# A change to a kernel

A Trainium2 kernel in Tile for eight cores. Each change is traced through the code before it is run; then its result is given, and at the end why.

## The inputs

From the reference program:

~~~python
D_MODEL = 1024
BATCH = 1
SEQ = 1024
DEPTH = 1
ATT_GROUPS = ((128, 1), (512, 4), (2048, 16))
ATT_HEADS_PER_GROUP = 4
ATT_HEADS = ATT_HEADS_PER_GROUP * len(ATT_GROUPS)
ATT_HEAD_DIM = 128
ATT_BLOCK = 128
ATT_W = ATT_HEADS * ATT_HEAD_DIM
ATT_OUT_W = ATT_HEADS_PER_GROUP * ATT_HEAD_DIM
RET_HEADS = 4
RET_QK_DIM = D_MODEL // RET_HEADS
RET_V_DIM = 2 * D_MODEL // RET_HEADS
RET_QK_W = RET_HEADS * RET_QK_DIM
RET_V_W = RET_HEADS * RET_V_DIM
RET_CHUNK = 128
D_FF = 4 * D_MODEL
IN_SPLITS = (ATT_W, ATT_W, ATT_W, RET_QK_W, RET_QK_W, RET_V_W, RET_V_W, D_MODEL, D_MODEL)
IN_W = sum(IN_SPLITS)
EPS = 1e-6
kernel_name = 'hybrid_dilated_attention_retention_block'
_drawn_inputs = setup_float32
def setup_float32(seed: int = 0) -> dict:
    key = jax.random.key(0)
    ks = jax.random.split(key, 14)
    def nrm(k, shape, scale):
        return scale * jax.random.normal(k, shape, jnp.float32)
    return {
        'x': nrm(ks[0], (BATCH, SEQ, D_MODEL), 1.0),
        'norm1_g': 1.0 + nrm(ks[1], (DEPTH, D_MODEL), 0.02),
        'w_in': nrm(ks[2], (DEPTH, D_MODEL, IN_W), D_MODEL ** -0.5),
        'q_norm_g': 1.0 + nrm(ks[3], (DEPTH, ATT_HEADS, ATT_HEAD_DIM), 0.02),
        'k_norm_g': 1.0 + nrm(ks[4], (DEPTH, ATT_HEADS, ATT_HEAD_DIM), 0.02),
        'ret_gn_g': 1.0 + nrm(ks[5], (DEPTH, RET_V_W), 0.02),
        'ret_gn_b': nrm(ks[6], (DEPTH, RET_V_W), 0.02),
        'w_proj_a': nrm(ks[7], (DEPTH, ATT_OUT_W, D_MODEL), ATT_OUT_W ** -0.5),
        'w_proj_b': nrm(ks[8], (DEPTH, RET_V_W, D_MODEL), RET_V_W ** -0.5),
        'w_out': nrm(ks[9], (DEPTH, D_MODEL, D_MODEL), D_MODEL ** -0.5),
        'norm2_g': 1.0 + nrm(ks[10], (DEPTH, D_MODEL), 0.02),
        'w_up': nrm(ks[11], (DEPTH, D_MODEL, D_FF), D_MODEL ** -0.5),
        'w_down': nrm(ks[12], (DEPTH, D_FF, D_MODEL), D_FF ** -0.5),
    }
def setup_float32(seed=0):
    import zlib
    import numpy as np
    out = dict(_drawn_inputs(seed))
    spreads = {}
    factors = {'norm1_g': 3.518,
     'q_norm_g': 8.0,
     'k_norm_g': 8.0,
     'ret_gn_g': 8.0,
     'ret_gn_b': 8.0,
     'norm2_g': 11.417}
    for name, (base, spread) in spreads.items():
        noise = np.random.default_rng([zlib.crc32(name.encode()), seed]).standard_normal(out[name].shape)
        drawn = base * np.exp(spread * noise) if base else spread * noise
        out[name] = jnp.asarray(drawn.astype(out[name].dtype))
    for name, factor in factors.items():
        out[name] = (out[name] * factor).astype(out[name].dtype)
    return out
def setup_inputs():
    return {k: jnp.asarray(v).astype(jnp.bfloat16) for k, v in setup_float32(0).items()}
~~~

## The kernel

This version passes the check below.

~~~python
import numpy as np
import ml_dtypes
import concourse.bass as bass
from concourse import mybir
BF = mybir.dt.bfloat16
F32 = mybir.dt.float32
ALU = mybir.AluOpType
ACT = mybir.ActivationFunctionType
EPS = 1e-6
P = 128
NEG = -1.0e30
MANUAL = {mybir.EngineType.PE}
LNEXP = "natural_log_exp_and_others"
GROUPS = [list(range(8))]
def input_shard_spec():
    return {}
def _att_bias():
    i = np.arange(128)[:, None].astype(np.float64)
    j = np.arange(128)[None, :].astype(np.float64)
    out = np.zeros((4, 128, 3, 256), np.float32)
    for p in range(4):
        for g, dil in enumerate((1, 4, 16)):
            slope = 2.0 ** (-8.0 * (g * 4 + p + 1) / 12.0)
            for kb in range(2):
                d = i - j + (128 if kb == 0 else 0)
                if g < 2:
                    ok = (d >= 0) & (d <= 128)
                    b = -slope * d * dil
                else:
                    ok = (d >= 0) & (d % 4 == 0)
                    b = -slope * d * 4
                out[p, :, g, kb * 128:(kb + 1) * 128] = np.where(ok, b, NEG)
    return out.reshape(4, 128, 768)
def _ret_table():
    b = np.arange(128)[:, None].astype(np.float64)
    c = np.arange(1024)[None, :].astype(np.float64)
    out = np.zeros((4, 128, 1024), np.float64)
    for p in range(4):
        lg = np.log(1.0 - 2.0 ** (-5.0 - p))
        d = c - b
        out[p] = np.where(d >= 0, np.exp(lg * np.maximum(d, 0.0)), 0.0) / 16.0
    return out.astype(ml_dtypes.bfloat16)
def _consts():
    eye = np.eye(128, dtype=np.float32)
    E = np.zeros((128, 4, 224), np.float32)
    for r in range(4):
        for i in range(r, 128, 4):
            E[i, r, 96 + (i - r) // 4] = 1.0
    H = np.zeros((128, 516), np.float32)
    for l in range(128):
        H[l, 4 * l + 3] = 1.0
    return np.concatenate([eye, E.reshape(128, 896), H], axis=1).astype(ml_dtypes.bfloat16)
def kernel(tc, ins, outs):
    nc = tc.nc
    out = outs[0]
    x = ins["x"][0]
    w_in = ins["w_in"][0].rearrange("(k p) c -> p k c", p=P)
    wproja = ins["w_proj_a"][0].rearrange("(k p) c -> p k c", p=P)
    wprojb = ins["w_proj_b"][0].rearrange("(k p) c -> p k c", p=P)
    wout_d = ins["w_out"][0].rearrange("(k p) c -> p k c", p=P)
    wup_d = ins["w_up"][0].rearrange("(k p) c -> p k c", p=P)
    wdn_d = ins["w_down"][0].rearrange("(k p) c -> p k c", p=P)
    c_bias = nc.inline_tensor(_att_bias(), name="c_bias")
    c_ret = nc.inline_tensor(_ret_table(), name="c_ret")
    c_mat = nc.inline_tensor(_consts(), name="c_mat")
    pid = nc.partition_id()
    spid = nc.sync.partition_id()
    pair = nc.sync.snap(spid // 2, min_val=0, max_val=3)
    vec, act, pe, pool, sp = nc.vector, nc.scalar, nc.tensor, nc.gpsimd, nc.sync
    def bank(ps, tag, dtype=F32, name=None):
        n = 512 if dtype == F32 else 1024
        return ps.tile([P, n], dtype, tag=tag, name=name or tag)
    with tc.sbuf_pool(name="base", bufs=1, side="left") as base, \
            tc.sbuf_pool(name="wlate", bufs=1, side="left") as wl:
        ident = base.tile([P, 128], BF, name="ident")
        ones = base.tile([P, 128], BF, name="ones")
        sr = base.tile([P, 16, 512], BF, name="sr")
        send = sr[:, 0:8, :]
        recv = sr[:, 8:16, :]
        gat = sr[:].rearrange("p (r a) f -> p r (a f)", a=2)
        x_own = base.tile([P, 1024], BF, name="x_own")
        xT_own = base.tile([P, 8, 128], BF, name="xT_own")
        xg_own = base.tile([P, 8, 128], BF, name="xg_own")
        rB_own = base.tile([P, 128], F32, name="rB_own")
        prow = base.tile([8, 128], BF, name="prow")
        pcol = base.tile([P, 8], F32, name="pcol")
        gBT = base.tile([P, 8, 128], BF, name="gBT")
        g2T = base.tile([P, 8, 128], BF, name="g2T")
        xt = [recv[:, 2 * t:2 * t + 2, :].rearrange("p a b -> p (a b)") if t < 4
              else send[:, 2 * (t - 4):2 * (t - 4) + 2, :].rearrange("p a b -> p (a b)") for t in range(8)]
        act.dma_start(out=ident[:], in_=c_mat[:, 0:128])
        for t in range(4):
            (sp if t % 2 == 0 else act).dma_start(out=xt[t], in_=x[t * P:(t + 1) * P, :])
        def load_x1():
            for t in range(4, 8):
                sp.dma_start(out=xt[t], in_=x[t * P:(t + 1) * P, :])
        pool.dma_start(out=prow[0:8, :], in_=ins["norm1_g"][0].rearrange("(k p) -> k p", p=P))
        vec.memset(ones[:], 1.0)
        act.preload_act_table_set(LNEXP)
        wout = wl.tile([P, 8, 1024], BF, name="wout")
        XT = wl.tile([P, 16, 512], BF, name="XT")
        W3 = wl.tile([P, 24, 512], BF, name="W3")
        wup0 = wl.tile([P, 8, 512], BF, name="wup0")
        wup = [wup0[:], W3[:, 0:8, :], W3[:, 8:16, :], W3[:, 16:24, :], XT[:, 0:8, :], XT[:, 8:16, :]]
        xT = XT[:].rearrange("p (k a) b -> p k (a b)", a=2)
        def w3(a, b, k):
            return W3[:, a:b, :].rearrange("p a b -> p (a b)").rearrange("p (k c) -> p k c", k=k)
        def load_up(i):
            sp.dma_start(out=wup[i], in_=wup_d[:, :, i * 512:(i + 1) * 512])
        right = tc.sbuf_pool(name="wproj", bufs=1, side="right")
        wp = right.__enter__()
        wpa = wp.tile([P, 4, 1024], BF, name="wpa")
        wpb = wp.tile([P, 16, 1024], BF, name="wpb")
        wgb = wp.tile([P, 8, 1024], BF, name="wgb")
        def prefetch():
            sp.dma_start(out=wgb[:], in_=w_in[:, :, 11776:12800])
            sp.dma_start(out=wpa[:], in_=wproja)
            sp.dma_start(out=wpb[:, 0:8, :], in_=wprojb[:, 0:8, :])
            sp.dma_start(out=wpb[:, 8:16, :], in_=wprojb[:, 8:16, :])
            sp.dma_start(out=wout[:], in_=wout_d)
            load_up(0)
        lnexp_after, pre_silu = [], []
        def nosync(later, earlier):
            tc.add_manual_dep(later.ins, earlier.ins.name,
                              mybir.DependencyInfo(mybir.DependencyClass.NoSync, mybir.DependencyReason.DATA), reason="table order")
        def rsqrt(dst, src, bias=0.0):
            a = act.activation(out=dst, in_=src, func=ACT.Ln, bias=bias)
            e = act.activation(out=dst, in_=dst, func=ACT.Exp, scale=-0.5)
            pre_silu.append(e)
            for p_ in lnexp_after:
                nosync(a, p_)
        def x_prep(ps, tag, ss, t, junk):
            tp = bank(ps, tag, BF)
            for k in range(8):
                pe.transpose(tp[:, k * 128:(k + 1) * 128], xt[t][:, k * 128:(k + 1) * 128], ident[:])
            vec.tensor_tensor(out=xT[:, :, t * 128:(t + 1) * 128],
                              in0=tp[:].rearrange("p (k t) -> p k t", k=8), in1=gBT[:], op=ALU.mult)
            act.activation(out=junk, in_=xt[t], func=ACT.Square, accum_out=ss[:, t:t + 1])
        def drive(units, *steps):
            for u in units:
                u()
                for g in steps:
                    next(g, None)
        def drain(g):
            for _ in g:
                pass
        def g_prep(ps, tag):
            tp = bank(ps, tag, BF)
            pe.transpose(tp[:, 0:8], prow[0:8, :], ident[0:8, 0:8])
            vec.tensor_copy(out=pcol[:, 0:8], in_=tp[:, 0:8])
            vec.tensor_copy(out=gBT[:], in_=pcol[:, 0:8].unsqueeze(2).to_broadcast([P, 8, 128]))
        def own_prep(ar, ps, tag):
            tp0 = bank(ps, tag, BF)
            pe.transpose(tp0[:, 0:8], prow2[0:8, :], ident[0:8, 0:8])
            g2c = ar.tile([P, 8], F32, name="g2c")
            vec.tensor_copy(out=g2c[:], in_=tp0[:, 0:8])
            pool.tensor_copy(out=g2T[:], in_=g2c[:].unsqueeze(2).to_broadcast([P, 8, 128]))
            tp = bank(ps, tag, BF)
            for k in range(8):
                pe.transpose(tp[:, k * 128:(k + 1) * 128], x_own[:, k * 128:(k + 1) * 128], ident[:])
            vec.tensor_copy(out=xT_own[:].rearrange("p k t -> p (k t)"), in_=tp[:])
            pool.tensor_tensor(out=xg_own[:], in0=xT_own[:], in1=gBT[:], op=ALU.mult)
            so = ar.tile([P, 1], F32, name="so")
            act.activation(out=x_own[:], in_=x_own[:], func=ACT.Square, accum_out=so[:])
            mo = ar.tile([P, 1], F32, name="mo")
            vec.tensor_scalar(out=mo[:], in0=so[:], scalar1=1.0 / 1024, scalar2=EPS, op0=ALU.mult, op1=ALU.add)
            ro = ar.tile([P, 1], F32, name="ro")
            rsqrt(ro[:], mo[:])
            rb = ar.tile([P, 128], BF, name="rbo", bufs=1)
            vec.tensor_scalar(out=rb[:], in0=ones[:], scalar1=ro[:], scalar2=None, op0=ALU.mult)
            rp = bank(ps, tag)
            pe.matmul(rp[:, 0:128], lhsT=rb[:], rhs=ident[:], start=True, stop=True)
            vec.tensor_copy(out=rB_own[:], in_=rp[:, 0:128])
        prow2 = base.tile([8, 128], BF, name="prow2")
        qrow = base.tile([6, 128], BF, name="qrow")
        def common_loads():
            pool.dma_start(out=prow2[:], in_=ins["norm2_g"][0].rearrange("(k p) -> k p", p=P))
            sp.dma_start(out=x_own[:], in_=x[bass.ds(spid * P, P), :])
        def retention():
            with tc.sbuf_pool(name="ret", bufs=1, side="left") as ar, \
                    tc.sbuf_pool(name="rwork", bufs=2, side="left") as wk_, \
                    tc.psum_pool(name="rps", bufs=1) as ps:
                ss = ar.tile([P, 8], F32, name="ss")
                wq, wk, wv, wg = w3(0, 4, 8), w3(4, 8, 8), W3[:, 8:16, :], W3[:, 16:24, :]
                rt = ar.tile([P, 1024], BF, name="rt")
                gnG = ar.tile([P, 512], BF, name="gnG")
                gnB = ar.tile([P, 512], BF, name="gnB")
                sp.dma_start(out=wq, in_=w_in[:, :, bass.ds(pair * 256 + 4608, 256)])
                sp.dma_start(out=wk, in_=w_in[:, :, bass.ds(pair * 256 + 5632, 256)])
                sp.dma_start(out=wv, in_=w_in[:, :, bass.ds(pair * 512 + 6656, 512)])
                sp.dma_start(out=wg, in_=w_in[:, :, bass.ds(pair * 512 + 8704, 512)])
                load_x1()
                sp.dma_start(out=rt[:], in_=c_ret[bass.ds(pair, 1), :, :].rearrange("a p c -> (a p) c"))
                sp.dma_start(out=gnG[:], in_=ins["ret_gn_g"][0:1, bass.ds(pair * 512, 512)].to_broadcast([P, 512]))
                sp.dma_start(out=gnB[:], in_=ins["ret_gn_b"][0:1, bass.ds(pair * 512, 512)].to_broadcast([P, 512]))
                common_loads()
                prefetch()
                qT = ar.tile([P, 2, 1024], BF, name="qT")
                kT = ar.tile([P, 2, 1024], BF, name="kT")
                v = ar.tile([P, 8, 512], BF, name="v")
                sgt = ar.tile([P, 8, 512], BF, name="sgt")
                G2 = ar.tile([P, 8, 512], BF, name="G2")
                mse = ar.tile([P, 8], F32, name="mse")
                r2 = ar.tile([P, 8], F32, name="r2")
                r1 = ar.tile([P, 8], F32, name="r1")
                epsr = ar.tile([P, 8], F32, name="epsr")
                sT = [ar.tile([P, (8 - j) * 128], BF, name=f"sT{j}") for j in range(8)]
                class PS:
                    def tile(self, shape, dtype, tag=None, name=None):
                        return ps.tile(shape, dtype, tag=tag, name=name, bufs={"tp": 2, "mm": 4, "o": 2}[tag])
                psx = PS()
                sched = tc.manual_schedule(engines=MANUAL)
                sched.__enter__()
                g_prep(psx, "tp")
                def stats(h):
                    s = slice(4 * h, 4 * h + 4)
                    vec.tensor_scalar(out=mse[:, s], in0=ss[:, s], scalar1=1.0 / 1024, scalar2=EPS, op0=ALU.mult, op1=ALU.add)
                    vec.reciprocal(out=r2[:, s], in_=mse[:, s])
                    rsqrt(r1[:, s], mse[:, s])
                    vec.tensor_scalar(out=epsr[:, s], in0=mse[:, s], scalar1=EPS, scalar2=None, op0=ALU.mult)
                def proj_T(dst, w, h, d):
                    pt = bank(psx, "mm")
                    for k in range(8):
                        pe.matmul(pt[:], lhsT=w[:, k, d * 128:(d + 1) * 128], rhs=xT[:, k, h * 512:(h + 1) * 512],
                                  start=(k == 0), stop=(k == 7))
                    act.copy(out=dst[:, d, h * 512:(h + 1) * 512], in_=pt[:])
                def proj_v(t):
                    pt = bank(psx, "mm")
                    for k in range(8):
                        pe.matmul(pt[:], lhsT=xT[:, k, t * 128:(t + 1) * 128], rhs=wv[:, k, :],
                                  start=(k == 0), stop=(k == 7))
                    act.activation(out=v[:, t, :], in_=pt[:], func=ACT.Copy, scale=r2[:, t:t + 1])
                silus = []
                def proj_g(t):
                    pt = bank(psx, "mm")
                    for k in range(8):
                        pe.matmul(pt[:], lhsT=xT[:, k, t * 128:(t + 1) * 128], rhs=wg[:, k, :],
                                  start=(k == 0), stop=(k == 7))
                    sl = act.activation(out=sgt[:, t, :], in_=pt[:], func=ACT.Silu, scale=r1[:, t:t + 1])
                    silus.append(sl)
                    for p_ in pre_silu:
                        nosync(sl, p_)
                    pool.tensor_tensor(out=G2[:, t, :], in0=sgt[:, t, :], in1=gnB[:], op=ALU.mult)
                    pool.tensor_tensor(out=sgt[:, t, :], in0=sgt[:, t, :], in1=gnG[:], op=ALU.mult)
                def qk(h, j):
                    q0 = max(j, 4 * h) * 128
                    n = (h + 1) * 512 - q0
                    pt = bank(psx, "mm")
                    for d in range(2):
                        pe.matmul(pt[:, 0:n], lhsT=kT[:, d, j * 128:(j + 1) * 128], rhs=qT[:, d, q0:q0 + n],
                                  start=(d == 0), stop=(d == 1))
                    o = q0 - j * 128
                    vec.tensor_tensor(out=sT[j][:, o:o + n], in0=pt[:, 0:n], in1=rt[:, o:o + n], op=ALU.mult)
                def av(i):
                    o = bank(psx, "o")
                    for j in range(i + 1):
                        pe.matmul(o[:], lhsT=sT[j][:, (i - j) * 128:(i - j + 1) * 128], rhs=v[:, j, :],
                                  start=(j == 0), stop=(j == i))
                    st = wk_.tile([P, 6], F32, tag="st", name="st")
                    mv = wk_.tile([P, 2], F32, tag="mv", name="mv")
                    rs = wk_.tile([P, 1], F32, tag="rs", name="rs")
                    nm = wk_.tile([P, 1], F32, tag="nm", name="nm")
                    vec.bn_stats(out=st[:], in_=o[:])
                    vec.bn_aggr(out=mv[:], in_=st[:])
                    rsqrt(rs[:], mv[:, 1:2], epsr[:, i:i + 1])
                    vec.tensor_scalar(out=nm[:], in0=mv[:, 0:1], scalar1=rs[:], scalar2=-1.0, op0=ALU.mult, op1=ALU.mult)
                    nr = wk_.tile([P, 512], BF, tag="nr", name="nr")
                    act.activation(out=nr[:], in_=o[:], func=ACT.Identity, bias=nm[:], scale=rs[:])
                    t1 = wk_.tile([P, 512], BF, tag="t1", name="t1")
                    vec.tensor_tensor(out=t1[:], in0=nr[:], in1=sgt[:, i, :], op=ALU.mult)
                    t2 = wk_.tile([P, 512], BF, tag="t2", name="t2")
                    vec.tensor_tensor(out=t2[:], in0=t1[:], in1=G2[:, i, :], op=ALU.add)
                    def fin():
                        tp = bank(psx, "tp", BF)
                        for c in range(4):
                            pe.transpose(tp[:, c * 128:(c + 1) * 128], t2[:, c * 128:(c + 1) * 128], ident[:])
                        act.copy(out=send[:, i, :], in_=tp[:, 0:512])
                    return fin
                def avs(chunks):
                    f = None
                    for i in chunks:
                        n = av(i)
                        yield
                        if f:
                            f()
                        f = n
                    yield
                    f()
                def junk():
                    return wk_.tile([P, 1024], BF, tag="junk", name="junk")[:]
                def xp(t):
                    x_prep(psx, "tp", ss, t, junk())
                for t in range(4):
                    xp(t)
                drive([lambda d=d: proj_T(qT, wq, 0, d) for d in range(2)])
                stats(0)
                drive([lambda d=d: proj_T(kT, wk, 0, d) for d in range(2)] + [lambda t=t: proj_v(t) for t in range(4)])
                for t in range(4, 8):
                    xp(t)
                qk(0, 0)
                qk(0, 1)
                qk(0, 2)
                qk(0, 3)
                drive([lambda d=d: proj_T(qT, wq, 1, d) for d in range(2)])
                stats(1)
                own_prep(wk_, psx, "tp")
                drive([lambda t=t: proj_g(t) for t in range(8)])
                load_up(3)
                pre = act.preload_act_table_set(LNEXP)
                for si in silus:
                    nosync(pre, si)
                lnexp_after.append(pre)
                g = avs(range(4))
                drive([lambda d=d: proj_T(kT, wk, 1, d) for d in range(2)], g)
                load_up(1)
                def v_qk(t):
                    proj_v(t)
                    qk(1, 2 * t - 8)
                    qk(1, 2 * t - 7)
                drive([lambda t=t: v_qk(t) for t in range(4, 8)], g)
                drain(g)
                for i in (2, 4, 5):
                    load_up(i)
                drain(avs(range(4, 8)))
                lnexp_after.clear()
                sched.__exit__(None, None, None)
        def attention():
            with tc.sbuf_pool(name="att", bufs=1, side="left") as ar, \
                    tc.sbuf_pool(name="awork", bufs=2, side="left") as wk_, \
                    tc.psum_pool(name="aps", bufs=1) as ps:
                ss = ar.tile([P, 8], F32, name="ss")
                wqk = [w3(2 * n, 2 * n + 2, 8) for n in range(6)]
                wv = w3(12, 18, 8).rearrange("p k (g c) -> p k g c", g=3)
                wga = w3(18, 22, 8)
                bias = ar.tile([P, 3, 256], F32, name="bias")
                cm = ar.tile([P, 1412], BF, name="cm")
                for m, nm in ((0, "q_norm_g"), (1, "k_norm_g")):
                    sp.dma_start(out=qrow[3 * m:3 * m + 3, :],
                                 in_=ins[nm][0].rearrange("(g h) d -> g h d", h=4)[:, bass.ds(pair, 1), :].rearrange("g h d -> (g h) d"))
                for g in range(3):
                    for m in range(2):
                        sp.dma_start(out=wqk[2 * g + m], in_=w_in[:, :, bass.ds(pair * 128 + (m * 1536 + g * 512), 128)])
                load_x1()
                sp.dma_start(out=cm[:], in_=c_mat[:, 128:1540])
                for g in range(3):
                    sp.dma_start(out=wv[:, :, g, :], in_=w_in[:, :, bass.ds(pair * 128 + (3072 + g * 512), 128)])
                sp.dma_start(out=bias[:].rearrange("p g c -> p (g c)"), in_=c_bias[bass.ds(pair, 1), :, :].rearrange("a p c -> (a p) c"))
                sp.dma_start(out=wga, in_=w_in[:, :, bass.ds(pair * 256 + 10752, 256)])
                common_loads()
                prefetch()
                E = cm[:, 0:896].rearrange("p (r c) -> p r c", r=4)
                H = cm[:, 896:1412]
                qT = [ar.tile([P, 1024], BF, name=f"qT{g}") for g in range(3)]
                kT = [ar.tile([P, 1024], BF, name=f"kT{g}") for g in range(3)]
                va = ar.tile([P, 8, 128], BF, name="va")
                vb = ar.tile([P, 8, 256], BF, name="vb")
                mse = ar.tile([P, 8], F32, name="mse")
                r1 = ar.tile([P, 8], F32, name="r1")
                epsr = ar.tile([P, 8], F32, name="epsr")
                hilo = ar.tile([P, 8, 2], BF, name="hilo")
                rS = ar.tile([P, 8], F32, name="rS")
                eB = ar.tile([P, 1024], BF, name="eB")
                rB = ar.tile([P, 1024], F32, name="rB")
                gqk = ar.tile([P, 6], F32, name="gqk")
                class PS:
                    def tile(self, shape, dtype, tag=None, name=None):
                        return ps.tile(shape, dtype, tag=tag, name=name, bufs={"g": 3, "mm": 3, "o": 1, "den": 1}[tag])
                psx = PS()
                sched = tc.manual_schedule(engines=MANUAL)
                sched.__enter__()
                g_prep(psx, "g")
                def stats(h):
                    s = slice(4 * h, 4 * h + 4)
                    vec.tensor_scalar(out=mse[:, s], in0=ss[:, s], scalar1=1.0 / 1024, scalar2=EPS, op0=ALU.mult, op1=ALU.add)
                    rsqrt(r1[:, s], mse[:, s])
                    vec.tensor_scalar(out=epsr[:, s], in0=mse[:, s], scalar1=EPS, scalar2=None, op0=ALU.mult)
                    vec.tensor_copy(out=hilo[:, s, 0], in_=r1[:, s])
                    vec.tensor_tensor(out=hilo[:, s, 1], in0=r1[:, s], in1=hilo[:, s, 0], op=ALU.subtract)
                    for src, dst in ((epsr, eB), (r1, rB)):
                        dg = wk_.tile([P, 4, 128], BF, tag="pB", name="dg")
                        vec.tensor_tensor(out=dg[:], in0=ident[:].unsqueeze(1).to_broadcast([P, 4, 128]),
                                          in1=src[:, s].unsqueeze(2).to_broadcast([P, 4, 128]), op=ALU.mult)
                        pb = bank(psx, "g")
                        pe.matmul(pb[:], lhsT=ones[:], rhs=dg[:].rearrange("p a b -> p (a b)"), start=True, stop=True)
                        act.copy(out=dst[:, h * 512:(h + 1) * 512], in_=pb[:])
                def stats_s(h):
                    s = slice(4 * h, 4 * h + 4)
                    pr = bank(psx, "g")
                    for r in range(4):
                        for j in range(4):
                            pe.matmul(pr[:, 2 * r:2 * r + 2], lhsT=E[:, r, 96 - 32 * j:224 - 32 * j], rhs=hilo[:, 4 * h + j, :],
                                      start=(j == 0), stop=(j == 3))
                    vec.tensor_reduce(out=rS[:, s], in_=pr[:, 0:8].rearrange("p (r t) -> p r t", t=2),
                                      axis=mybir.AxisListType.X, op=ALU.add)
                fins = []
                def proj_qk(h, g, m):
                    hs = slice(h * 512, (h + 1) * 512)
                    w = wqk[2 * g + m]
                    dst = (qT, kT)[m][g]
                    pt = bank(psx, "mm")
                    for k in range(8):
                        pe.matmul(pt[:], lhsT=w[:, k, :], rhs=xT[:, k, hs], start=(k == 0), stop=(k == 7))
                    sq = wk_.tile([P, 512], BF, tag="sq", name="sq")
                    act.activation(out=sq[:], in_=pt[:], func=ACT.Square)
                    vec.tensor_tensor(out=sq[:], in0=sq[:], in1=eB[:, hs], op=ALU.add)
                    def fin():
                        sp_ = bank(psx, "g")
                        pe.matmul(sp_[:], lhsT=ones[:], rhs=sq[:], start=True, stop=True)
                        rr = wk_.tile([P, 512], F32, tag="f", name="rr", bufs=3)
                        act.activation(out=rr[:], in_=sp_[:], func=ACT.Ln, scale=1.0 / 128)
                        act.activation(out=rr[:], in_=rr[:], func=ACT.Exp, scale=-0.5)
                        vec.scalar_tensor_tensor(out=dst[:, hs], in0=pt[:], scalar=gqk[:, 3 * m + g:3 * m + g + 1], in1=rr[:],
                                                 op0=ALU.mult, op1=ALU.mult)
                    fins.append(fin)
                    if len(fins) > 1:
                        fins.pop(0)()
                def tok_s(ap, h, r):
                    return ap[:, h * 512:(h + 1) * 512].rearrange("p (l r) -> p l r", r=4)[:, :, r]
                def proj_va(t):
                    pt = bank(psx, "mm")
                    for k in range(8):
                        pe.matmul(pt[:, 0:128], lhsT=xT[:, k, t * 128:(t + 1) * 128], rhs=wv[:, k, 0, :],
                                  start=(k == 0), stop=(k == 7))
                    act.activation(out=va[:, t, :], in_=pt[:, 0:128], func=ACT.Copy, scale=r1[:, t:t + 1])
                def proj_vb(t):
                    pt = bank(psx, "mm")
                    for k in range(8):
                        pe.matmul(pt[:, 0:256], lhsT=tok_s(xT[:, k, :], t // 4, t % 4), rhs=wv[:, k, 1:3, :].rearrange("p a b -> p (a b)"),
                                  start=(k == 0), stop=(k == 7))
                    act.activation(out=vb[:, t, :], in_=pt[:, 0:256], func=ACT.Copy, scale=rS[:, t:t + 1])
                def soft(h):
                    mA = wk_.tile([P, 4], BF, tag="mA", name="mA")
                    mB = wk_.tile([P, 4], BF, tag="mB", name="mB")
                    sA, sB = [], []
                    for u in range(4):
                        c = 4 * h + u
                        nA = 128 if c == 0 else 256
                        k0 = 0 if c == 0 else (c - 1) * 128
                        pt = bank(psx, "g")
                        pe.matmul(pt[:, 0:nA], lhsT=qT[0][:, c * 128:(c + 1) * 128], rhs=kT[0][:, k0:k0 + nA], start=True, stop=True)
                        s = wk_.tile([P, 256], F32, tag=f"sA{u}", name="sA", bufs=1)
                        vec.tensor_tensor_reduce(out=s[:, 0:nA], in0=pt[:, 0:nA], in1=bias[:, 0, 256 - nA:256], scale=1.0, scalar=NEG,
                                                 op0=ALU.add, op1=ALU.max, accum_out=mA[:, u:u + 1])
                        sA.append((s, nA))
                        nB = 128 * (h + 1)
                        pt = bank(psx, "g")
                        for g in (1, 2):
                            if h == 0:
                                keys = tok_s(kT[g], 0, u)
                            else:
                                keys = kT[g][:].rearrange("p (l r) -> p l r", r=4)[:, :, u]
                            pe.matmul(pt[:, (g - 1) * nB:g * nB], lhsT=tok_s(qT[g], h, u), rhs=keys, start=True, stop=True)
                        s = wk_.tile([P, 512], F32, tag=f"sB{u}", name="sB", bufs=1)
                        vec.tensor_tensor_reduce(out=s[:, 0:2 * nB].rearrange("p (g n) -> p g n", g=2),
                                                 in0=pt[:, 0:2 * nB].rearrange("p (g n) -> p g n", g=2),
                                                 in1=bias[:, 1:3, 256 - nB:256], scale=1.0, scalar=NEG,
                                                 op0=ALU.add, op1=ALU.max, accum_out=mB[:, u:u + 1])
                        sB.append((s, nB))
                        yield
                    pm = bank(psx, "g")
                    for r in range(4):
                        for j in range(4):
                            pe.matmul(pm[:, r:r + 1], lhsT=E[:, r, 96 - 32 * j:224 - 32 * j], rhs=mA[:, j:j + 1],
                                      start=(j == 0), stop=(j == 3))
                    for j in range(4):
                        for r in range(4):
                            o = 3 - r + 128 * j
                            pe.matmul(pm[:, 4 + j:5 + j], lhsT=H[:, o:o + 128], rhs=mB[:, r:r + 1],
                                      start=(r == 0), stop=(r == 3))
                    nM = wk_.tile([P, 8], F32, tag="nM", name="nM")
                    vec.tensor_tensor(out=nM[:, 0:4], in0=pm[:, 0:4], in1=mB[:], op=ALU.max)
                    vec.tensor_tensor(out=nM[:, 4:8], in0=pm[:, 4:8], in1=mA[:], op=ALU.max)
                    nN = wk_.tile([P, 8], F32, tag="nN", name="nN")
                    vec.tensor_scalar(out=nN[:], in0=nM[:], scalar1=-1.0, scalar2=None, op0=ALU.mult)
                    yield
                    oT = bank(psx, "o")
                    dn = bank(psx, "den")
                    pts = []
                    for u in range(4):
                        s, nA = sA[u]
                        pA = wk_.tile([P, 256], BF, tag="pA", name="pA")
                        act.activation(out=pA[:, 0:nA], in_=s[:, 0:nA], func=ACT.Exp, bias=nN[:, 4 + u:5 + u])
                        s, nB = sB[u]
                        pB = wk_.tile([P, 512], BF, tag="pB", name="pB")
                        act.activation(out=pB[:, 0:2 * nB], in_=s[:, 0:2 * nB], func=ACT.Exp, bias=nN[:, u:u + 1])
                        tp = bank(psx, "g", BF)
                        n = 0
                        for b in range(nA // 128):
                            pe.transpose(tp[:, n * 128:(n + 1) * 128], pA[:, b * 128:(b + 1) * 128], ident[:])
                            n += 1
                        for b in range(2 * nB // 128):
                            pe.transpose(tp[:, n * 128:(n + 1) * 128], pB[:, b * 128:(b + 1) * 128], ident[:])
                            n += 1
                        pT = wk_.tile([P, 768], BF, tag=f"pT{u}", name="pT", bufs=1)
                        vec.tensor_copy(out=pT[:, 0:n * 128], in_=tp[:, 0:n * 128])
                        pts.append((pT, nA // 128, nB // 128))
                        yield
                    for u in range(4):
                        pT, a, _ = pts[u]
                        c = 4 * h + u
                        for b in range(a):
                            kb = c - (a - 1) + b
                            for dst, lhs in ((oT, va[:, kb, :]), (dn, ones[:])):
                                pe.matmul(dst[:, u * 128:(u + 1) * 128], lhsT=lhs, rhs=pT[:, b * 128:(b + 1) * 128],
                                          start=(u == 0 and b == 0), stop=False, skip_group_check=True)
                    yield
                    for u in range(4):
                        pT, a, nb = pts[u]
                        for g in range(2):
                            for b in range(nb):
                                n = a + g * nb + b
                                kt = 4 * b + u if h == 1 else u
                                last = g == 1 and b == nb - 1
                                for dst, lhs in ((oT, vb[:, kt, g * 128:(g + 1) * 128]), (dn, ones[:])):
                                    pe.matmul(dst[:].rearrange("p (l r) -> p l r", r=4)[:, :, u], lhsT=lhs,
                                              rhs=pT[:, n * 128:(n + 1) * 128], start=False, stop=last, skip_group_check=True)
                        yield
                    rc = wk_.tile([P, 512], F32, tag="f", name="rc", bufs=3)
                    act.activation(out=rc[:], in_=dn[:], func=ACT.Ln)
                    act.activation(out=rc[:], in_=rc[:], func=ACT.Exp, scale=-1.0)
                    vec.tensor_tensor(out=send[:, 4 * h:4 * h + 4, 0:128], in0=oT[:].rearrange("p (s t) -> p s t", s=4),
                                      in1=rc[:].rearrange("p (s t) -> p s t", s=4), op=ALU.mult)
                def gate_a(h, j):
                    hs = slice(h * 512, (h + 1) * 512)
                    if True:
                        pt = bank(psx, "mm")
                        for k in range(8):
                            pe.matmul(pt[:], lhsT=wga[:, k, j * 128:(j + 1) * 128], rhs=xT[:, k, hs], start=(k == 0), stop=(k == 7))
                        z = wk_.tile([P, 512], F32, tag="f", name="z", bufs=3)
                        vec.tensor_tensor(out=z[:], in0=pt[:], in1=rB[:, hs], op=ALU.mult)
                        vec.tensor_scalar(out=z[:], in0=z[:], scalar1=-80.0, scalar2=None, op0=ALU.max)
                        act.activation(out=z[:], in_=z[:], func=ACT.Exp, scale=-1.0)
                        act.activation(out=z[:], in_=z[:], func=ACT.Ln, bias=1.0)
                        act.activation(out=send[:, 4 * h:4 * h + 4, 128 + 128 * j:256 + 128 * j],
                                       in_=z[:].rearrange("p (s t) -> p s t", s=4), func=ACT.Exp, scale=-1.0)
                def gq_prep():
                    tp = bank(psx, "g", BF)
                    pe.transpose(tp[:, 0:6], qrow[0:6, :], ident[0:6, 0:6])
                    vec.tensor_scalar(out=gqk[:, 0:3], in0=tp[:, 0:3], scalar1=128.0 ** -0.5, scalar2=None, op0=ALU.mult)
                    vec.tensor_copy(out=gqk[:, 3:6], in_=tp[:, 3:6])
                def xp(t):
                    x_prep(psx, "g", ss, t, wk_.tile([P, 1024], BF, tag="f", name="junk", bufs=3)[:])
                for t in range(4):
                    xp(t)
                gq_prep()
                stats(0)
                for n in range(6):
                    proj_qk(0, n // 2, n % 2)
                for t in range(4, 8):
                    xp(t)
                fins.pop(0)()
                pool.memset(send[:, :, 384:512], 0.0)
                stats_s(0)
                stats(1)
                g0 = soft(0)
                drive([lambda t=t: proj_vb(t) for t in range(4)] + [lambda t=t: proj_va(t) for t in range(4)], g0)
                stats_s(1)
                drive([lambda n=n: proj_qk(1, n // 2, n % 2) for n in range(6)], g0)
                drain(g0)
                fins.pop(0)()
                g1 = soft(1)
                drive([lambda t=t: proj_vb(t) for t in range(4, 8)] + [lambda t=t: proj_va(t) for t in range(4, 8)], g1)
                own_prep(wk_, psx, "g")
                drive([lambda n=n: gate_a(n // 2, n % 2) for n in range(4)], g1)
                for i in range(1, 6):
                    load_up(i)
                drain(g1)
                sched.__exit__(None, None, None)
        with tc.If(pid % 2 == 0) as cmp:
            retention()
        with cmp.Else():
            attention()
        with tc.sbuf_pool(name="post", bufs=1, side="left") as po, tc.psum_pool(name="tps", bufs=8) as tps:
            wup += [po.tile([P, 8, 512], BF, name=f"wup{i}")[:] for i in range(6, 8)]
            wd = [po.tile([P, 32, 512], BF, name="wd0")]
            with tc.manual_schedule(engines={mybir.EngineType.Pool}), \
                    tc.collective(replica_groups=GROUPS, shared_outs=[recv], sems=1) as cc:
                (rsem,) = cc.sems
                inc = cc.remote_dma_broadcast_einops(recv, send, remote_sem=rsem, rearrange="R p S f -> S p R f")
                cc.wait_inc(rsem, inc, acquire=[recv])
                for i in range(6, 8):
                    pool.dma_start(out=wup[i], in_=wup_d[:, :, i * 512:(i + 1) * 512])
                for i in range(2):
                    pool.dma_start(out=wd[0][:, 16 * i:16 * i + 16, :], in_=wdn_d[:, 16 * i:16 * i + 16, 0:512])
            def q4(ap):
                return ap.rearrange("p (c t) -> p c t", c=4)
            sgb = po.tile([P, 8, 128], BF, name="sgb")
            for hb in range(2):
                pt = bank(tps, "t")
                for c in range(4):
                    for k in range(8):
                        ct = 4 * hb + c
                        pe.matmul(pt[:, c * 128:(c + 1) * 128], lhsT=wgb[:, k, ct * 128:(ct + 1) * 128], rhs=xg_own[:, k, :],
                                  start=(k == 0), stop=(k == 7))
                z = po.tile([P, 4, 128], F32, tag="z", name="z")
                vec.tensor_tensor(out=z[:], in0=q4(pt[:]), in1=rB_own[:].unsqueeze(1).to_broadcast([P, 4, 128]), op=ALU.mult)
                act.activation(out=sgb[:, 4 * hb:4 * hb + 4, :], in_=z[:], func=ACT.Sigmoid)
            yT = po.tile([P, 8, 128], BF, name="yT")
            for hb in range(2):
                pA, pB = bank(tps, "t"), bank(tps, "t")
                for c in range(4):
                    ct = 4 * hb + c
                    for k in range(4):
                        pe.matmul(pA[:, c * 128:(c + 1) * 128], lhsT=wpa[:, k, ct * 128:(ct + 1) * 128], rhs=recv[:, 2 * k + 1, 0:128],
                                  start=(k == 0), stop=(k == 3))
                t1 = po.tile([P, 4, 128], F32, tag="y1", name="y1")
                for i in range(2):
                    vec.tensor_tensor(out=t1[:, 2 * i:2 * i + 2, :], in0=q4(pA[:])[:, 2 * i:2 * i + 2, :],
                                      in1=recv[:, 2 * (2 * hb + i) + 1, 128:384].rearrange("p (a b) -> p a b", a=2), op=ALU.mult)
                for c in range(4):
                    ct = 4 * hb + c
                    for k in range(16):
                        pe.matmul(pB[:, c * 128:(c + 1) * 128], lhsT=wpb[:, k, ct * 128:(ct + 1) * 128],
                                  rhs=recv[:, 2 * (k // 4), (k % 4) * 128:(k % 4 + 1) * 128], start=(k == 0), stop=(k == 15))
                t2 = po.tile([P, 4, 128], F32, tag="y2", name="y2")
                vec.tensor_tensor(out=t2[:], in0=q4(pB[:]), in1=sgb[:, 4 * hb:4 * hb + 4, :], op=ALU.mult)
                vec.tensor_tensor(out=yT[:, 4 * hb:4 * hb + 4, :], in0=t1[:], in1=t2[:], op=ALU.add)
            right.__exit__(None, None, None)
            with tc.sbuf_pool(name="late", bufs=1, side="right") as la:
                wd.append(la.tile([P, 32, 512], BF, name="wd1"))
                for i in range(2):
                    sp.dma_start(out=wd[1][:, 16 * i:16 * i + 16, :], in_=wdn_d[:, 16 * i:16 * i + 16, 512:1024])
                hT = la.tile([P, 32, 128], BF, name="hT")
                x2T = la.tile([P, 8, 128], BF, name="x2T")
                xg2 = la.tile([P, 8, 128], BF, name="xg2")
                xps = [bank(tps, "t"), bank(tps, "t")]
                for kh in range(2):
                    for hb in range(2):
                        for c in range(4):
                            ct = 4 * hb + c
                            for k in range(4 * kh, 4 * kh + 4):
                                pe.matmul(xps[hb][:, c * 128:(c + 1) * 128], lhsT=wout[:, k, ct * 128:(ct + 1) * 128], rhs=yT[:, k, :],
                                          start=(k == 0 and c == 0), stop=(k == 7), skip_group_check=True)
                for hb in range(2):
                    s = slice(4 * hb, 4 * hb + 4)
                    vec.tensor_tensor(out=x2T[:, s, :], in0=q4(xps[hb][:]), in1=xT_own[:, s, :], op=ALU.add)
                    vec.tensor_tensor(out=xg2[:, s, :], in0=x2T[:, s, :], in1=g2T[:, s, :], op=ALU.mult)
                o_sb = la.tile([P, 1024], BF, name="o_sb")
                x2 = la.tile([P, 1024], BF, name="x2")
                sq = la.tile([P, 8, 128], BF, name="sq2")
                rr = la.tile([P, 1], F32, name="rr2")
                mm = la.tile([P, 1], F32, name="mm2")
                act.activation(out=sq[:], in_=x2T[:], func=ACT.Square)
                for ub in range(8):
                    pt = bank(tps, "t")
                    for c in range(4):
                        f = 4 * ub + c
                        for k in range(8):
                            pe.matmul(pt[:, c * 128:(c + 1) * 128], lhsT=wup[f // 4][:, k, (f % 4) * 128:(f % 4 + 1) * 128], rhs=xg2[:, k, :],
                                      start=(k == 0), stop=(k == 7))
                    rl = la.tile([P, 512], F32, tag="rl", name="rl", bufs=2)
                    act.activation(out=rl[:], in_=pt[:], func=ACT.Relu)
                    vec.tensor_tensor(out=hT[:, 4 * ub:4 * ub + 4, :], in0=q4(pt[:]), in1=q4(rl[:]), op=ALU.mult)
                    if ub == 1:
                        p2 = bank(tps, "t")
                        for k in range(8):
                            pe.matmul(p2[:, 0:1], lhsT=sq[:, k, :], rhs=ones[:, 0:1], start=(k == 0), stop=(k == 7))
                        vec.tensor_scalar(out=mm[:], in0=p2[:, 0:1], scalar1=1.0 / 1024, scalar2=EPS, op0=ALU.mult, op1=ALU.add)
                        vec.reciprocal(out=rr[:], in_=mm[:])
                        p3 = bank(tps, "t", BF)
                        for k in range(8):
                            pe.transpose(p3[:, k * 128:(k + 1) * 128], x2T[:, k, :], ident[:])
                        act.copy(out=x2[:], in_=p3[:])
                with tc.collective(replica_groups=GROUPS, shared_outs=[gat], sems=5) as cc:
                    for n, (a, b) in enumerate(((0, 256), (256, 512), (512, 768), (768, 896), (896, 1024))):
                        pt = bank(tps, "t")
                        w = wd[a // 512]
                        for f in range(32):
                            pe.matmul(pt[:, 0:b - a], lhsT=hT[:, f, :], rhs=w[:, f, a % 512:a % 512 + b - a], start=(f == 0), stop=(f == 31))
                        vec.scalar_tensor_tensor(out=o_sb[:, a:b], in0=pt[:, 0:b - a], scalar=rr[:], in1=x2[:, a:b], op0=ALU.mult, op1=ALU.add)
                        inc = cc.remote_dma_broadcast_einops(gat[:, :, a:b], o_sb[:, a:b], remote_sem=cc.sems[n], repeat="R p f -> S p R f")
                        cc.wait_inc(cc.sems[n], inc, acquire=[gat[:, :, a:b]])
                        sp.dma_start(out=out[0].rearrange("(r p) f -> p r f", p=P)[:, :, a:b], in_=gat[:, :, a:b])
~~~

## The check

Each version is built for the chip and then run in the instruction-level simulator with its race detector on. The run must end, and the outputs must be finite and agree with the reference within bounds. A version can fail by a data race, a semaphore race, a deadlock, NaN or inf, wrong values, a read of memory that it has not written, or a refusal by the build. The simulator fills memory that was never written with NaN and refuses most reads of bytes that still belong to an earlier tile. Tile gives a tile its slot at its first write; tiles of one tag take their slots in the order in which the code first writes them, while other ready work may be reordered; a deadlock over slots is found when the kernel is built.

## Change 1, to the kernel above

~~~diff
--- before.py
+++ after.py
@@ -135,6 +135,7 @@
                 pe.transpose(tp[:, k * 128:(k + 1) * 128], xt[t][:, k * 128:(k + 1) * 128], ident[:])
             vec.tensor_tensor(out=xT[:, :, t * 128:(t + 1) * 128],
                               in0=tp[:].rearrange("p (k t) -> p k t", k=8), in1=gBT[:], op=ALU.mult)
+        def x_sq(ss, t, junk):
             act.activation(out=junk, in_=xt[t], func=ACT.Square, accum_out=ss[:, t:t + 1])
         def drive(units, *steps):
             for u in units:
@@ -144,6 +145,10 @@
         def drain(g):
             for _ in g:
                 pass
+        def warm(ps, tag):
+            tp = bank(ps, tag)
+            for k in range(32):
+                pe.matmul(tp[:, 0:128], lhsT=ones[:], rhs=ones[:], start=True, stop=True)
         def g_prep(ps, tag):
             tp = bank(ps, tag, BF)
             pe.transpose(tp[:, 0:8], prow[0:8, :], ident[0:8, 0:8])
@@ -168,6 +173,7 @@
             rsqrt(ro[:], mo[:])
             rb = ar.tile([P, 128], BF, name="rbo", bufs=1)
             vec.tensor_scalar(out=rb[:], in0=ones[:], scalar1=ro[:], scalar2=None, op0=ALU.mult)
+            yield
             rp = bank(ps, tag)
             pe.matmul(rp[:, 0:128], lhsT=rb[:], rhs=ident[:], start=True, stop=True)
             vec.tensor_copy(out=rB_own[:], in_=rp[:, 0:128])
@@ -207,10 +213,11 @@
                 sT = [ar.tile([P, (8 - j) * 128], BF, name=f"sT{j}") for j in range(8)]
                 class PS:
                     def tile(self, shape, dtype, tag=None, name=None):
-                        return ps.tile(shape, dtype, tag=tag, name=name, bufs={"tp": 2, "mm": 4, "o": 2}[tag])
+                        return ps.tile(shape, dtype, tag=tag, name=name, bufs={"tp": 2, "mm": 3, "o": 3}[tag])
                 psx = PS()
                 sched = tc.manual_schedule(engines=MANUAL)
                 sched.__enter__()
+                warm(psx, "tp")
                 g_prep(psx, "tp")
                 def stats(h):
                     s = slice(4 * h, 4 * h + 4)
@@ -288,23 +295,23 @@
                     f()
                 def junk():
                     return wk_.tile([P, 1024], BF, tag="junk", name="junk")[:]
-                def xp(t):
-                    x_prep(psx, "tp", ss, t, junk())
+                def xp(t, sq=True):
+                    x_prep(psx, "tp", ss, t, None)
+                    if sq:
+                        x_sq(ss, t, junk())
                 for t in range(4):
                     xp(t)
                 drive([lambda d=d: proj_T(qT, wq, 0, d) for d in range(2)])
                 stats(0)
-                drive([lambda d=d: proj_T(kT, wk, 0, d) for d in range(2)] + [lambda t=t: proj_v(t) for t in range(4)])
-                for t in range(4, 8):
-                    xp(t)
-                qk(0, 0)
-                qk(0, 1)
-                qk(0, 2)
-                qk(0, 3)
-                drive([lambda d=d: proj_T(qT, wq, 1, d) for d in range(2)])
+                drive([lambda d=d: proj_T(kT, wk, 0, d) for d in range(2)])
+                drive([lambda t=t: (proj_v(t), xp(t + 4)) for t in range(4)])
+                own = own_prep(wk_, psx, "tp")
+                drive([lambda d=d: proj_T(qT, wq, 1, d) for d in range(2)], own)
                 stats(1)
-                own_prep(wk_, psx, "tp")
-                drive([lambda t=t: proj_g(t) for t in range(8)])
+                for t in range(8):
+                    proj_g(t)
+                    if t < 4:
+                        qk(0, t)
                 load_up(3)
                 pre = act.preload_act_table_set(LNEXP)
                 for si in silus:
@@ -319,8 +326,7 @@
                     qk(1, 2 * t - 7)
                 drive([lambda t=t: v_qk(t) for t in range(4, 8)], g)
                 drain(g)
-                for i in (2, 4, 5):
-                    load_up(i)
+                load_up(2)
                 drain(avs(range(4, 8)))
                 lnexp_after.clear()
                 sched.__exit__(None, None, None)
@@ -368,6 +374,7 @@
                 psx = PS()
                 sched = tc.manual_schedule(engines=MANUAL)
                 sched.__enter__()
+                warm(psx, "g")
                 g_prep(psx, "g")
                 def stats(h):
                     s = slice(4 * h, 4 * h + 4)
@@ -457,6 +464,7 @@
                                                  op0=ALU.add, op1=ALU.max, accum_out=mB[:, u:u + 1])
                         sB.append((s, nB))
                         yield
+                    yield
                     pm = bank(psx, "g")
                     for r in range(4):
                         for j in range(4):
@@ -539,31 +547,42 @@
                     vec.tensor_scalar(out=gqk[:, 0:3], in0=tp[:, 0:3], scalar1=128.0 ** -0.5, scalar2=None, op0=ALU.mult)
                     vec.tensor_copy(out=gqk[:, 3:6], in_=tp[:, 3:6])
                 def xp(t):
-                    x_prep(psx, "g", ss, t, wk_.tile([P, 1024], BF, tag="f", name="junk", bufs=3)[:])
+                    x_prep(psx, "g", ss, t, None)
+                def xs(t):
+                    x_sq(ss, t, wk_.tile([P, 1024], BF, tag="f", name="junk", bufs=3)[:])
                 for t in range(4):
                     xp(t)
+                    xs(t)
                 gq_prep()
+                proj_qk(0, 0, 0)
                 stats(0)
-                for n in range(6):
+                for n in range(1, 6):
                     proj_qk(0, n // 2, n % 2)
-                for t in range(4, 8):
-                    xp(t)
+                    if n > 1:
+                        xp(n + 2)
+                stats_s(0)
+                pool.memset(send[:, :, 384:512], 0.0)
+                g0 = soft(0)
+                proj_vb(0)
                 fins.pop(0)()
-                pool.memset(send[:, :, 384:512], 0.0)
-                stats_s(0)
+                xs(4)
+                drive([lambda t=t: (proj_vb(t), xs(t + 4)) for t in range(1, 4)], g0)
+                drive([lambda t=t: proj_va(t) for t in range(2)], g0)
                 stats(1)
-                g0 = soft(0)
-                drive([lambda t=t: proj_vb(t) for t in range(4)] + [lambda t=t: proj_va(t) for t in range(4)], g0)
-                stats_s(1)
+                drive([lambda t=t: proj_va(t) for t in range(2, 4)], g0)
                 drive([lambda n=n: proj_qk(1, n // 2, n % 2) for n in range(6)], g0)
                 drain(g0)
+                load_up(1)
+                own = own_prep(wk_, psx, "g")
+                gate_a(0, 0)
                 fins.pop(0)()
                 g1 = soft(1)
-                drive([lambda t=t: proj_vb(t) for t in range(4, 8)] + [lambda t=t: proj_va(t) for t in range(4, 8)], g1)
-                own_prep(wk_, psx, "g")
-                drive([lambda n=n: gate_a(n // 2, n % 2) for n in range(4)], g1)
-                for i in range(1, 6):
-                    load_up(i)
+                drive([lambda n=n: gate_a(n // 2, n % 2) for n in range(1, 4)], g1)
+                stats_s(1)
+                next(g1, None)
+                drive([lambda t=t: proj_vb(t) for t in range(4, 8)] + [lambda t=t: proj_va(t) for t in range(4, 8)], g1, own)
+                load_up(2)
+                load_up(3)
                 drain(g1)
                 sched.__exit__(None, None, None)
         with tc.If(pid % 2 == 0) as cmp:
@@ -578,7 +597,7 @@
                 (rsem,) = cc.sems
                 inc = cc.remote_dma_broadcast_einops(recv, send, remote_sem=rsem, rearrange="R p S f -> S p R f")
                 cc.wait_inc(rsem, inc, acquire=[recv])
-                for i in range(6, 8):
+                for i in range(4, 8):
                     pool.dma_start(out=wup[i], in_=wup_d[:, :, i * 512:(i + 1) * 512])
                 for i in range(2):
                     pool.dma_start(out=wd[0][:, 16 * i:16 * i + 16, :], in_=wdn_d[:, 16 * i:16 * i + 16, 0:512])
~~~

### Trace

1. The hunks in order.
- `x_prep` loses its Square, which becomes `x_sq` (reads `xt[t]`, writes `ss[:, t]`).
- `warm` is new: 32 matmuls of `ones` by `ones` into one bank of tag "tp" or "g".
- `own_prep` gains a `yield` before its last matmul and becomes a generator.
- Retention PSUM goes from tp 2, mm 4, o 2 to tp 2, mm 3, o 3. `warm(psx, "tp")` precedes `g_prep`.
- Retention order: x tiles 4..7 are prepared after each `proj_v`, `own` is driven by the second qT projection, and `qk(0, t)` follows `proj_g(t)`.
- Retention weight loads: `load_up(2)` in place of the loop over 2, 4 and 5.
- Attention: `warm(psx, "g")`, and one more `yield` in `soft` after the score loop.
- Attention order: `proj_qk(0, 0, 0)` ahead of `stats(0)`; memset of `send` ahead of `xs(4)` to `xs(7)`; `own`, gates, `stats_s(1)` and the V projections moved around `g1`.
- Loads 4 and 5 of `wup` go to the Pool queue after the collective.

2. `warm`. Operands are `ones` in SBUF, bf16, written by `vec.memset(ones[:], 1.0)` in the opening code. Output is `tp[:, 0:128]`, fp32, 512 bytes of one bank, each matmul with `start=True`. Nothing reads it. Is the slot returned? Its last access is the 32nd matmul, so the next "tp" or "g" tile can follow. Legal.

3. Retention banks: 2 + 3 + 3 = 8, the number of banks per partition. PE follows code order. Does three "mm" slots stall anything? `proj_g(t)` holds one until its Silu, and `qk(0, t)` one until its multiply. Neither consumer waits for a later PE instruction. In `avs`, `av(i+1)` is issued before `fin` of i, and the "o" bank is freed by `bn_stats` and the Identity, which do not depend on `fin`. This closes.

4. `own` in retention. `drive` has two units. After unit d=0 `next(own)` runs to the `yield`, rsqrt included; after d=1 it runs to the end. `rsqrt` therefore appends to `pre_silu` before any `proj_g`, as does `stats(1)`. Each Silu is placed after those, so the table order holds. In retention, do the squares of tiles 4..7 precede a write into `send`? The first `send[:, i, :]` write is in the `fin` of `avs(range(4))`, long after `xp(7)`. All eight entries of `ss` exist before `stats(1)`. `qk(0, 0..3)` needs qT and kT halves 0 only, and `sT` is complete before `avs`.

5. Weight loads. Retention `load_up(2)` overwrites `W3[:, 8:16, :]`, that is `wv`, after `proj_v(7)` in code. Attention `load_up(1)` overwrites blocks 0..7, which are `wqk[0..3]`, after the last `proj_qk`. `load_up(2)` and `load_up(3)` cover blocks 8..23, `wqk[4..5]`, `wv` and `wga`, after the last V projection and gate. Indices 4 and 5 are halves of `XT`, loaded after the `If`. The loop `range(4, 8)` runs after `wup += ...` gives eight entries. Closed.

6. Attention, `proj_qk(0, 0, 0)` before `stats(0)`. What does it read?
- `w = wqk[0]` and `xT[:, k, 0:512]`: loaded, and written by `xp(0..3)`.
- `act.activation(out=sq[:], in_=pt[:], func=ACT.Square)`: the bank just written.
- `vec.tensor_tensor(out=sq[:], in0=sq[:], in1=eB[:, hs], op=ALU.add)` with hs = 0:512.

Is that add inside the postponed `fin`? It is not: `def fin():` starts on the line after it. Who writes `eB`? It is made by `eB = ar.tile([P, 1024], BF, name="eB")`, and its only writer is `act.copy(out=dst[:, h * 512:(h + 1) * 512], in_=pb[:])` inside `stats(h)`. In the old order `stats(0)` came first. In the new order the code reads:
`gq_prep()`, `proj_qk(0, 0, 0)`, `stats(0)`.
At the add, `eB` has had no write at all, so the tile does not yet even have a slot, since a slot comes with the first write. Could scheduling move the copy ahead of the add? Dependencies follow code order, so the later copy is a write after that read, and must follow it. The read of never-written memory stands on every schedule.

7. `gqk` and the `fin` of that call: `gq_prep()` precedes, and the `fin` runs during `proj_qk(0, 0, 1)`. That part is sound. With n = 2..5, `xp(n + 2)` gives tiles 4..7, as required.

8. The memset. `xt[4..7]` are slices of `send`: `send[:, 2 * (t - 4):2 * (t - 4) + 2, :]`. `pool.memset(send[:, :, 384:512], 0.0)` now precedes `xs(4)` to `xs(7)`, which square those same tiles. Each token row of 1024 values spans two blocks of 512, and 128 of each are zeroed, 256 in all. `ss[:, 4:8]` would miss about a quarter of its sum, so `r1` for tokens 512..1023 would be about sqrt(4/3) = 1.155 times too large. It scales `va`, `vb` and the gate. The transposes in `xp(4..7)` come before the memset and are unharmed. This is a second fault: finite wrong numbers.

9. The `soft` generator with one more yield. Resumes 1..4 are scores, 5 is the bare yield, 6 the maxima, 7..10 the exponentials and transposes, 11 the `va` products, 12 onward `vb`.
- `g0`: three resumes after `proj_vb(1..3)`, two after `proj_va(0..1)`, two after `proj_va(2..3)`, then six. Resume 11 comes after every `va[0..3]`. Good; the pending `fin` runs before resume 1.
- `g1`: three resumes with gates, one by `next(g1, None)`, then unit 1 (`proj_vb(4)`) gives resume 5 and unit 7 (`proj_va(6)`) gives resume 11. That resume at u = 3 has c = 7 and kb up to 7, reading `va[:, 7, :]`. `proj_va(7)` is unit 8, issued afterwards. This is another read of bytes with no earlier write.

10. `own` in attention gets its two resumes within that drive of eight, so `rB_own` is finished. `stats_s(1)` follows `stats(1)` and precedes `proj_vb(4)`. Both close.

11. Ranking. The first met, in code order and certain on every schedule, is the add that reads `eB[:, 0:512]` ahead of its only writer. The `va[:, 7, :]` read later is of the same kind; the zeroed squares would give wrong values only if the run got that far. The forecast is a refusal or failure over a read of memory never written. If the read were let through, NaN would follow from it.

Verdict before the run: it reads memory that it has not written, or goes out of bounds (chance of passing: 2 in 100).

### Result

The version read memory that it had not written, or went out of bounds.

~~~text
concourse.bass_interp.WorkerFailure: Worker process crashed during simulation: 2 (exit code 1), 4 (exit code 1), 6 (exit code 1), 8 (exit code 1)
Worker 2 raised RuntimeError: Attempt to read data for sbuf tensor eB_948 (id: 132) accessed memory that's uninitialized
(The other workers' errors are in this exception's `raised`, and on stderr.)
~~~

## Trying a fix

Step 6 found this fault: `eB_948` is `eB`, read by the add of `proj_qk(0, 0, 0)` before `stats(0)` writes it. The add moves into the postponed `fin`. The memset of step 8 and the `va` read of step 9 are mended too.

~~~diff
--- before.py
+++ after.py
@@ -410,6 +410,6 @@
                     sq = wk_.tile([P, 512], BF, tag="sq", name="sq")
                     act.activation(out=sq[:], in_=pt[:], func=ACT.Square)
-                    vec.tensor_tensor(out=sq[:], in0=sq[:], in1=eB[:, hs], op=ALU.add)
                     def fin():
+                        vec.tensor_tensor(out=sq[:], in0=sq[:], in1=eB[:, hs], op=ALU.add)
                         sp_ = bank(psx, "g")
                         pe.matmul(sp_[:], lhsT=ones[:], rhs=sq[:], start=True, stop=True)
@@ -562,5 +562,4 @@
                         xp(n + 2)
                 stats_s(0)
-                pool.memset(send[:, :, 384:512], 0.0)
                 g0 = soft(0)
                 proj_vb(0)
@@ -568,4 +567,5 @@
                 xs(4)
                 drive([lambda t=t: (proj_vb(t), xs(t + 4)) for t in range(1, 4)], g0)
+                pool.memset(send[:, :, 384:512], 0.0)
                 drive([lambda t=t: proj_va(t) for t in range(2)], g0)
                 stats(1)
@@ -581,5 +581,5 @@
                 stats_s(1)
                 next(g1, None)
-                drive([lambda t=t: proj_vb(t) for t in range(4, 8)] + [lambda t=t: proj_va(t) for t in range(4, 8)], g1, own)
+                drive([lambda t=t: proj_va(t) for t in range(4, 8)] + [lambda t=t: proj_vb(t) for t in range(4, 8)], g1, own)
                 load_up(2)
                 load_up(3)
~~~

The first `fin` runs in `proj_qk(0, 0, 1)`, after `stats(0)`; two `sq` slots still suffice. The memset follows `xs(7)`. With `proj_va` first, resume 11 of `g1` has all of `va`, and resume 12 needs only `vb` tiles 0 and 4. Bank counts and SBUF sizes stay as they are. The remaining risk is a fault past the first stop, in the retention arm or the four Pool-queue loads. Chance of passing: 85 in 100.

The patched version passed the check.

The pass shows that the `eB` read is gone and that nothing else in the patched version fails the check; the patched version was not run on a chip. The add in `fin` cures the fault, and the early projection stays. What is given up is the memset's early place and the order of the last V projections. By the code, putting `stats(0)` first again would also remove the `eB` read, at the cost of that part of the change. No run tested the memset or `va` hunk alone.

## Why change 1 failed

An operand needs its write ahead of its read in code order, because dependencies follow that order and a later write cannot serve an earlier read. The rule comes from the code and the simulator's message. Before the change, `stats(0)` stood ahead of all six projections and protected the add. A chip would be harmed: by the code, whatever bytes lie in `eB` enter the norm of group 0's queries for tokens 0 to 511 (not run on a chip).

The trace in hindsight. The forecast was right, and step 6 decided it. Step 4 goes too far where it says that `sT` is complete before `avs`: `qk(0, 0..3)` has written only the parts that `avs(range(4))` reads, and the `qk(1, j)` calls write the rest before `avs(range(4, 8))`. The order is still sound.

The failing run settles only the `eB` read. Steps 8 and 9 hold on recount: 256 of 1024 squares would be lost, and unit 7 of the last drive gives resume 11, before `proj_va(7)`. Neither fault was run alone. The patched version has neither: its memset follows `xs(7)`, and all of `va` is issued by unit 4.

To carry over. When a call is moved ahead of the statistics that feed it, separate what its body executes at once from what it postpones in a closure, and find the writer of every operand the body reads.
